# SSD stage: splitting the transposed cumulative sums of the prompt tiles into bf16 parts, and the tensor engine's waits on that work

A Trainium2 kernel in raw Bass, reviewed for correctness before it was run.

## The reference

~~~python
import math
import jax, jax.numpy as jnp
from jax import lax
import numpy as np
D_MODEL = 1024
BATCH = 1
SEQ = 2048
DEPTH = 1
DEC_BATCH = 8
DEC_SEQ = 16
PAST_LEN = 512
CHUNK = 64
D_MIX = 2 * D_MODEL
D_SSM = D_MIX // 2
SSD_HEAD_DIM = 64
N_SSD_HEADS = D_SSM // SSD_HEAD_DIM
N_SSD_GROUPS = 2
D_STATE = 128
CONV_W = 4
CONV_DIM = D_SSM + 2 * N_SSD_GROUPS * D_STATE
D_ATT = D_MIX - D_SSM
ATT_HEAD_DIM = 128
N_ATT_HEADS = D_ATT // ATT_HEAD_DIM
N_KV_HEADS = 2
IDX_HEADS = 8
IDX_DIM = 64
TOPK_MAX = 256
Q_BLOCK = 128
ALPHA = (2.0 * DEPTH) ** 0.25
BETA = (8.0 * DEPTH) ** -0.25
LN_EPS = 1e-5
RMS_EPS = 1e-5
SPLITS = (D_SSM,
          CONV_DIM,
          N_SSD_HEADS,
          N_ATT_HEADS * ATT_HEAD_DIM,
          N_KV_HEADS * ATT_HEAD_DIM,
          N_KV_HEADS * ATT_HEAD_DIM,
          D_ATT,
          IDX_HEADS * IDX_DIM,
          IDX_DIM,
          IDX_HEADS)
D_IN = sum(SPLITS)
kernel_name = 'hybrid_ssd_dsa_streaming_step'
F32 = jnp.float32
def project(x, w_in):
    B, L, _ = x.shape
    h = jnp.einsum('bld,de->ble', x, w_in)
    cuts = np.cumsum(SPLITS)[:-1].tolist()
    z_s, xbc, dtr, q, k, v, z_a, qi, ki, wi = jnp.split(h, cuts, axis=-1)
    q = q.reshape(B, L, N_KV_HEADS, N_ATT_HEADS // N_KV_HEADS, ATT_HEAD_DIM)
    k = k.reshape(B, L, N_KV_HEADS, ATT_HEAD_DIM)
    v = v.reshape(B, L, N_KV_HEADS, ATT_HEAD_DIM)
    qi = qi.reshape(B, L, IDX_HEADS, IDX_DIM)
    return z_s, xbc, dtr, q, k, v, z_a, qi, ki, wi
def alibi_slopes():
    return 2.0 ** (-8.0 * jnp.arange(1, N_ATT_HEADS + 1, dtype=F32) / N_ATT_HEADS)
def causal_dwconv(xbc, conv_prev, conv_w, conv_b):
    L = xbc.shape[1]
    xpad = jnp.concatenate([conv_prev.astype(xbc.dtype), xbc], axis=1)
    out = conv_b + xpad[:, 0:L] * conv_w[0]
    for j in range(1, CONV_W):
        out = out + xpad[:, j:j + L] * conv_w[j]
    return jax.nn.silu(out), xpad[:, -(CONV_W - 1):]
def ssd_scan(x, dt, a_neg, bm, cm, s0, q_len):
    B, L, H, P = x.shape
    G = N_SSD_GROUPS
    R = H // G
    N = bm.shape[-1]
    C = L // q_len
    x = x.reshape(B, C, q_len, G, R, P)
    dt = dt.reshape(B, C, q_len, G, R)
    bm = bm.reshape(B, C, q_len, G, N)
    cm = cm.reshape(B, C, q_len, G, N)
    a = dt * a_neg.reshape(G, R)
    xd = x * dt[..., None]
    acum = jnp.cumsum(a, axis=2)
    causal = jnp.tril(jnp.ones((q_len, q_len), dtype=bool))
    seg = acum[:, :, :, None] - acum[:, :, None, :]
    decay = jnp.exp(jnp.where(causal[:, :, None, None], seg, -jnp.inf))
    cb = jnp.einsum('bcign,bcjgn->bcijg', cm, bm)
    y_diag = jnp.einsum('bcijgr,bcjgrp->bcigrp', cb[..., None] * decay, xd)
    to_end = jnp.exp(acum[:, :, -1:] - acum)
    chunk_states = jnp.einsum('bcjgn,bcjgrp->bcgrpn', bm, xd * to_end[..., None])
    chunk_decay = jnp.exp(acum[:, :, -1])
    def step(s, inp):
        st, dec = inp
        return dec[..., None, None] * s + st, s
    s_final, s_prev = lax.scan(step, s0.reshape(B, G, R, P, N),
                               (jnp.moveaxis(chunk_states, 1, 0), jnp.moveaxis(chunk_decay, 1, 0)))
    s_prev = jnp.moveaxis(s_prev, 0, 1)
    y_off = jnp.einsum('bcign,bcgrpn->bcigrp', cm, s_prev) * jnp.exp(acum)[..., None]
    y = (y_diag + y_off).reshape(B, L, H, P)
    return y, s_final.reshape(B, H, P, N)
def ssd_branch(z, xbc, dt_raw, conv_prev, ssm_prev, q_len,
               conv_w, conv_b, dt_bias, a_log, d_skip, norm_w):
    B, L, _ = z.shape
    xbc, conv_new = causal_dwconv(xbc, conv_prev, conv_w, conv_b)
    xs, bm, cm = jnp.split(xbc, [D_SSM, D_SSM + N_SSD_GROUPS * D_STATE], axis=-1)
    xs = xs.reshape(B, L, N_SSD_HEADS, SSD_HEAD_DIM).astype(F32)
    bm = bm.reshape(B, L, N_SSD_GROUPS, D_STATE).astype(F32)
    cm = cm.reshape(B, L, N_SSD_GROUPS, D_STATE).astype(F32)
    dt = jax.nn.softplus(dt_raw.astype(F32) + dt_bias.astype(F32))
    a_neg = -jnp.exp(a_log.astype(F32))
    y, ssm_new = ssd_scan(xs, dt, a_neg, bm, cm, ssm_prev.astype(F32), q_len)
    y = y + d_skip.astype(F32)[:, None] * xs
    g = y.reshape(B, L, D_SSM) * jax.nn.silu(z.astype(F32))
    g = g.reshape(B, L, N_SSD_GROUPS, D_SSM // N_SSD_GROUPS)
    g = g * lax.rsqrt(jnp.mean(g * g, axis=-1, keepdims=True) + RMS_EPS)
    out = g.reshape(B, L, D_SSM) * norm_w.astype(F32)
    return out.astype(z.dtype), conv_new, ssm_new.astype(ssm_prev.dtype)
def dsa_attend(q, qi, wi, qpos, k_all, v_all, ki_all, k_sel):
    L = k_all.shape[1]
    kpos = jnp.arange(L, dtype=jnp.int32)
    s = jnp.einsum('bqhd,bld->bqhl', qi.astype(F32), ki_all.astype(F32)) * IDX_DIM ** -0.5
    score = jnp.einsum('bqh,bqhl->bql', wi.astype(F32) * IDX_HEADS ** -0.5, jax.nn.relu(s))
    chunk_end = (qpos // CHUNK + 1) * CHUNK - 1
    admissible = kpos[None, :] <= chunk_end[:, None]
    score = jnp.where(admissible[None], score, -jnp.inf)
    top_val, top_idx = lax.top_k(score, k_sel)
    valid = jnp.isfinite(top_val)
    gather = jax.vmap(lambda rows, ids: rows[ids])
    k_g = gather(k_all, top_idx).astype(F32)
    v_g = gather(v_all, top_idx).astype(F32)
    logits = jnp.einsum('bqgrd,bqkgd->bqgrk', q.astype(F32), k_g) * ATT_HEAD_DIM ** -0.5
    dist = jnp.abs(qpos[None, :, None] - top_idx).astype(F32)
    slopes = alibi_slopes().reshape(N_KV_HEADS, N_ATT_HEADS // N_KV_HEADS)
    logits = logits - slopes[None, None, :, :, None] * dist[:, :, None, None, :]
    logits = jnp.where(valid[:, :, None, None, :], logits, -jnp.inf)
    p = jax.nn.softmax(logits, axis=-1)
    out = jnp.einsum('bqgrk,bqkgd->bqgrd', p, v_g)
    return out.astype(q.dtype)
def merge_and_norm(x, y_ssd, y_att, z_att, w_out, ln_g, ln_b):
    B, L, _ = x.shape
    att = y_att.reshape(B, L, D_ATT) * jax.nn.silu(z_att)
    mix = jnp.einsum('ble,ed->bld', jnp.concatenate([y_ssd, att], axis=-1), w_out)
    h = ALPHA * x.astype(F32) + mix.astype(F32)
    mu = jnp.mean(h, axis=-1, keepdims=True)
    hc = h - mu
    var = jnp.mean(hc * hc, axis=-1, keepdims=True)
    y = hc * lax.rsqrt(var + LN_EPS) * ln_g.astype(F32) + ln_b.astype(F32)
    return y.astype(x.dtype)
def setup_inputs(seed: int = 0) -> dict:
    key = jax.random.key(seed)
    ks = jax.random.split(key, 18)
    nrm = jax.random.normal
    dt0 = jnp.exp(jax.random.uniform(ks[9], (N_SSD_HEADS,), minval=math.log(1e-3), maxval=math.log(1e-1)))
    return {
        'x_prompt': nrm(ks[0], (BATCH, SEQ, D_MODEL), F32),
        'x_sample': nrm(ks[1], (DEC_BATCH, DEC_SEQ, D_MODEL), F32),
        'cache_k': nrm(ks[2], (DEC_BATCH, PAST_LEN, N_KV_HEADS, ATT_HEAD_DIM), F32),
        'cache_v': nrm(ks[3], (DEC_BATCH, PAST_LEN, N_KV_HEADS, ATT_HEAD_DIM), F32),
        'cache_kidx': nrm(ks[4], (DEC_BATCH, PAST_LEN, IDX_DIM), F32),
        'state_ssm': 0.1 * nrm(ks[5], (DEC_BATCH, N_SSD_HEADS, SSD_HEAD_DIM, D_STATE), F32),
        'state_conv': nrm(ks[6], (DEC_BATCH, CONV_W - 1, CONV_DIM), F32),
        'w_in': nrm(ks[7], (D_MODEL, D_IN), F32) * D_MODEL ** -0.5,
        'conv_w': nrm(ks[8], (CONV_W, CONV_DIM), F32) * CONV_W ** -0.5,
        'conv_b': 0.01 * nrm(ks[10], (CONV_DIM,), F32),
        'dt_bias': dt0 + jnp.log(-jnp.expm1(-dt0)),
        'a_log': jnp.log(jax.random.uniform(ks[11], (N_SSD_HEADS,), minval=1.0, maxval=16.0)),
        'd_skip': 1.0 + 0.1 * nrm(ks[12], (N_SSD_HEADS,), F32),
        'ssd_norm_w': 1.0 + 0.1 * nrm(ks[13], (D_SSM,), F32),
        'w_out': nrm(ks[14], (D_MIX, D_MODEL), F32) * (D_MIX ** -0.5) * BETA,
        'ln_g': 1.0 + 0.1 * nrm(ks[15], (D_MODEL,), F32),
        'ln_b': 0.01 * nrm(ks[16], (D_MODEL,), F32),
    }
def reference(x_prompt, x_sample, cache_k, cache_v, cache_kidx, state_ssm, state_conv,
              w_in, conv_w, conv_b, dt_bias, a_log, d_skip, ssd_norm_w, w_out, ln_g, ln_b):
    for _layer in range(DEPTH):
        B, S, _ = x_prompt.shape
        z_s, xbc, dtr, q, k_p, v_p, z_a, qi, ki_p, wi = project(x_prompt, w_in)
        conv0 = jnp.zeros((B, CONV_W - 1, CONV_DIM), x_prompt.dtype)
        ssm0 = jnp.zeros((B, N_SSD_HEADS, SSD_HEAD_DIM, D_STATE), state_ssm.dtype)
        y_ssd_p, conv_p, ssm_p = ssd_branch(z_s, xbc, dtr, conv0, ssm0, CHUNK,
                                            conv_w, conv_b, dt_bias, a_log, d_skip, ssd_norm_w)
        k_sel_p = min(TOPK_MAX, S // 4)
        nb = S // Q_BLOCK
        def blocks(a):
            return jnp.moveaxis(a.reshape((B, nb, Q_BLOCK) + a.shape[2:]), 1, 0)
        qpos_p = jnp.arange(S, dtype=jnp.int32).reshape(nb, Q_BLOCK)
        att_p = lax.map(lambda a: dsa_attend(a[0], a[1], a[2], a[3], k_p, v_p, ki_p, k_sel_p),
                        (blocks(q), blocks(qi), blocks(wi), qpos_p))
        att_p = jnp.moveaxis(att_p, 0, 1).reshape(B, S, D_ATT)
        y_prompt = merge_and_norm(x_prompt, y_ssd_p, att_p, z_a, w_out, ln_g, ln_b)
        Bd, T, _ = x_sample.shape
        P = cache_k.shape[1]
        z_s2, xbc2, dtr2, q2, k_s, v_s, z_a2, qi2, ki_s, wi2 = project(x_sample, w_in)
        y_ssd_s, conv_s, ssm_s = ssd_branch(z_s2, xbc2, dtr2, state_conv, state_ssm, T,
                                            conv_w, conv_b, dt_bias, a_log, d_skip, ssd_norm_w)
        k_all = jnp.concatenate([cache_k, k_s], axis=1)
        v_all = jnp.concatenate([cache_v, v_s], axis=1)
        ki_all = jnp.concatenate([cache_kidx, ki_s], axis=1)
        k_sel_s = min(TOPK_MAX, (P + T) // 4)
        qpos_s = P + jnp.arange(T, dtype=jnp.int32)
        att_s = dsa_attend(q2, qi2, wi2, qpos_s, k_all, v_all, ki_all, k_sel_s).reshape(Bd, T, D_ATT)
        y_sample = merge_and_norm(x_sample, y_ssd_s, att_s, z_a2, w_out, ln_g, ln_b)
    return (y_prompt, y_sample, k_p, v_p, ki_p, ssm_p, conv_p, k_s, v_s, ki_s, ssm_s, conv_s)
_drawn_inputs = setup_inputs
def setup_inputs(seed=0):
    import zlib
    import numpy as np
    out = dict(_drawn_inputs(seed))
    spreads = {}
    factors = {'conv_b': 3.419, 'd_skip': 2.823, 'ln_b': 5.74}
    for name, (base, spread) in spreads.items():
        noise = np.random.default_rng([zlib.crc32(name.encode()), seed]).standard_normal(out[name].shape)
        drawn = base * np.exp(spread * noise) if base else spread * noise
        out[name] = __import__('jax').numpy.asarray(drawn.astype(out[name].dtype))
    for name, factor in factors.items():
        out[name] = (out[name] * factor).astype(out[name].dtype)
    return out
~~~

## The kernel before

This version passed the check below.

Parts that the change does not touch are left out, as marked.

~~~python
from contextlib import ExitStack
import numpy as np
import concourse.bass as bass
from concourse import mybir
from concourse.alu_op_type import AluOpType as ALU
F32 = mybir.dt.float32
BF16 = mybir.dt.bfloat16
I32 = mybir.dt.int32
F32R = mybir.dt.float32r
ACT = mybir.ActivationFunctionType
P = 128
D = 1024
SEQ = 2048
NB, NT = 8, 16
PAST = 512
CHUNK = 64
H, HP, NS = 16, 64, 128
DS = H * HP
CONVC = DS + 4 * NS
AH, HD, KVG = 8, 128, 2
IH, ID = 8, 64
TOPK = 256
TOPK_S = (PAST + NT) // 4
LS = PAST + NT
ALPHA = 2.0 ** 0.25
SLOPES = [2.0 ** (-8.0 * h / AH) for h in range(1, AH + 1)]
EPS = 1e-5
BIG = 1e30
FLOOR = -3e38
KT = D // P
TILES = SEQ // P
ST = TILES
TOK = SEQ + P
C_ZS, C_XBC, C_DT, C_Q, C_K, C_V, C_ZA, C_QI, C_KI, C_WI = (
    0, 1024, 2560, 2576, 3600, 3856, 4112, 5136, 5648, 5712)
D_IN = 5720
CUTS = [(c, min(512, TOK - c)) for c in range(0, TOK, 512)]
PARTS = [(0, 0), (1, 0), (0, 1)]
SEL0 = TOPK // P
SEL = [ST] + list(range(SEL0, TILES))
def keys_of(t):
    return LS if t == ST else P * (t + 1)
SOFF = {}
# ... lines 44 to 47 left out
SALL = _o
NSEL = len(SEL)
# ... lines 50 to 56 left out
CONV_ROWS = NB * 3 + 4 + 1
CONV_OPS = 11
# ... lines 59 to 77 left out
SBUF_END = 229344
class Build:
    def __init__(self, nc, ins, outs):
# ... lines 81 to 92 left out
        self.featT = nc.dram_tensor("featT", [22, P, TOK], F32).ap()
        self.gate_s = nc.dram_tensor("gate_s", [TOK, DS], F32).ap()
        self.gate_a = nc.dram_tensor("gate_a", [TOK, DS], F32).ap()
        self.x_tok = nc.dram_tensor("x_tok", [TOK, DS], F32).ap()
        self.y_ssd = nc.dram_tensor("y_ssd", [TOK, DS], F32).ap()
        self.x_parts = nc.dram_tensor("x_parts", [2, P, KT, TOK], F32).ap()
        self.y_att = nc.dram_tensor("y_att", [TOK, DS], F32).ap()
        self.masks = nc.dram_tensor("masks", [P, SALL], BF16).ap()
# ... lines 101 to 114 left out
def semaphores(nc, ctx):
    def sem(name):
        s = ctx.enter_context(nc.semaphore(name))
# ... lines 118 to 120 left out
def stage_index(nc, b):
    with ExitStack() as ctx:
        sem = semaphores(nc, ctx)
        PS, S = b.PS, b.S
        NW = 4 * P + ID + H + IH
        NR = ID + H + IH
# ... lines 127 to 158 left out
        x_st = [nc.alloc_semaphore(name=f"x_st{i}") for i in range(2)]
# ... lines 160 to 162 left out
        ki_st = [nc.alloc_semaphore(name=f"ki_st{i}") for i in range(2)]
# ... lines 164 to 168 left out
        NC = len(CUTS)
# ... lines 170 to 175 left out
        def schedule(turn, part, done, back, unit, keys, params):
# ... lines 177 to 207 left out
            left = left[4 * NB:]
            for i, u in enumerate(units[NC - 1]):
                score(u)
                for v in left[4 * i:4 * i + 4]:
# ... lines 212 to 217 left out
        NU = sum(len(u) for u in units)
        with nc.Block() as block:
            @block.sync
            def _(sp):
# ... lines 222 to 227 left out
                for half in range(2):
                    kk = slice(4 * half, 4 * half + 4)
                    for d, c, n in ((0, C_QI, 4 * P), (4 * P, C_KI, ID), (4 * P + ID, C_DT, H),
                                    (4 * P + ID + H, C_WI, IH)):
# ... lines 232 to 243 left out
            def _(pool):
                def store_keys(j):
# ... lines 246 to 249 left out
                    else:
                        pool.dma_start(b.ki_p[j * 512:(j + 1) * 512, :].rearrange("(n p) d -> p n d", p=P),
                                       kst[:, j % 2, 0:n, :]).then_inc(ki_st[j % 2], 16)
                for c, (c0, w) in enumerate(CUTS):
                    for part, ready in enumerate((x_hi, x_lo)):
                        pool.wait_ge(ready, tiles_of[c][-1] + 1)
                        for j in range(2):
                            pool.dma_start(b.x_parts[part, :, 4 * j:4 * j + 4, c0:c0 + w],
                                           xp(c, part, j, slice(0, w)).bitcast(F32)).then_inc(x_st[c % 2], 16)
                    if c:
                        store_keys(c - 1)
# ... lines 261 to 266 left out
                pool.wait_ge(q_hi, 8 * NC)
                for i, h in enumerate(sample_h):
                    if i >= 2:
                        pool.wait_ge(sim_ready, sample_at[i - 2] + 1)
# ... lines 271 to 278 left out
            def _(pe):
# ... lines 280 to 290 left out
                def part(c, f, k):
# ... lines 292 to 303 left out
                    if n == 0 and k % 4 == 0:
                        pe.wait_ge(w_hi, k // 4 + 1)
                        pe.wait_ge(w_lo, k // 4 + 1)
                    for i, (a, x) in enumerate(PARTS):
                        last = mm(PS[0:mcols, 2 + n % 2, 0:w], wp[a][:, k, f * P:f * P + mcols],
                                  xp(c, x, k // 4, slice(0, w))[:, k % 4, :], start=(k == 0 and i == 0),
                                  stop=(k == KT - 1 and i == 2))
                    if k == KT - 1:
                        last.then_inc(proj, 1)
                def back(j):
                    pe.wait_ge(k_raw, j + 1)
                    wait(pe, ki_out, j)
                    wait(pe, dw_out, j)
                    for i, t in enumerate(tiles_of[j]):
                        last = nc.tensor.transpose(PS[:, 7, i * NR:(i + 1) * NR], kdw[0:NR, i * P:(i + 1) * P],
                                                   b.ident[0:NR, 0:NR])
# ... lines 320 to 363 left out
            def _(act):
                cp = nc.scalar.copy
                def turn(t):
# ... lines 367 to 371 left out
                    for j in range(2):
                        last = cp(xp(c, 0, j, slice((t % 4) * P, (t % 4 + 1) * P)),
                                  PS[:, o + j, :].rearrange("p (k c) -> p k c", c=P))
                    last.then_inc(x_hi, 1)
# ... lines 376 to 379 left out
                def done(c, f):
                    n, w = 5 * c + f, CUTS[c][1]
                    act.wait_ge(proj, n + 1)
                    if f < 4:
                        for r in range(2):
                            q = slice(r * ID, (r + 1) * ID)
                            cp(qs[q, c % 2, 2 * f + r, 0:w], PS[q, 2 + n % 2, 0:w]).then_inc(q_hi, 1)
                    else:
# ... lines 388 to 415 left out
            def _(dve):
                v = nc.vector
                def turn(t):
                    c, o = t // 4, 2 * (t % 2) if t < 4 else 0
                    dve.wait_ge(x_hi, t + 1)
                    cols = slice((t % 4) * P, (t % 4 + 1) * P)
                    for j in range(2):
                        last = v.tensor_tensor(xp(c, 1, j, cols), PS[:, o + j, :].rearrange("p (k c) -> p k c", c=P),
                                               xp(c, 0, j, cols), ALU.subtract)
                    last.then_inc(x_lo, 1)
                    if t == 3:
                        for half in range(2):
                            kk = slice(4 * half, 4 * half + 4)
                            dve.wait_ge(w_hi, half + 1)
                            v.tensor_tensor(wp[1][:, kk, :], raw[:, kk, :], wp[0][:, kk, :], ALU.subtract
                                            ).then_inc(w_lo, 1)
                def done(c, f):
                    n, w = 5 * c + f, CUTS[c][1]
                    if f < 4:
                        for r in range(2):
                            q, other = slice(r * ID, (r + 1) * ID), slice((1 - r) * ID, (2 - r) * ID)
                            dve.wait_ge(q_hi, 2 * (4 * c + f) + r + 1)
                            v.tensor_tensor(qs[other, c % 2, 2 * f + r, 0:w], PS[q, 2 + n % 2, 0:w],
                                            qs[q, c % 2, 2 * f + r, 0:w], ALU.subtract).then_inc(q_lo, 1)
                    else:
                        cols = slice(CUTS[c][0], CUTS[c][0] + w)
                        dve.wait_ge(k_hi, c + 1)
                        for r in range(2):
# ... lines 444 to 446 left out
                def back(j):
                    dve.wait_ge(rows_turned, j + 1)
                    wait(dve, ki_st[j % 2], 16 * (j // 2))
                    n = len(tiles_of[j])
                    ts = slice(tiles_of[j][0], tiles_of[j][-1] + 1)
                    src = PS[:, 7, 0:n * NR].rearrange("p (n c) -> p n c", c=NR)
                    v.tensor_copy(kst[:, j % 2, 0:n, :], src[:, :, 0:ID]).then_inc(ki_out, 1)
# ... lines 454 to 490 left out
def stage_project(nc, b):
    with ExitStack() as ctx:
        sem = semaphores(nc, ctx)
        PS, S = b.PS, b.S
        m = b.map("project", b.work)
        HALF = [(0, 9), (9, TILES + 1)]
        HW = 9 * P
# ... lines 498 to 519 left out
        st_out = [nc.alloc_semaphore(name=f"st_out{i}") for i in range(4)]
        step, counted, sel = sem("step"), sem("counted"), sem("sel")
        SEL_STEPS = 2 + 5 * NSEL
        dt_in, pre_a, pre_v = sem("dt_in"), sem("pre_a"), sem("pre_v")
        mask_st = [sem("mask_st0"), sem("mask_st1")]
        LOWS = [t for t in SEL if SOFF[t] < (SALL + 1) // 2]
# ... lines 526 to 530 left out
        NF = len(fcols)
# ... lines 532 to 536 left out
        LATE = 5 * (HALF[1][1] - HALF[1][0])
        silu_at = [int(4.5 + 3.7 * f) for f in range(NF2)]
        turn_at = [silu_at[f] + 3 for f in range(XF)]
        GRP = [(4 * j, min(4, TILES + 1 - 4 * j)) for j in range(5)]
        silu_before, turned_by = {}, []
        late = 0
        for hf, (t0, t1) in enumerate(HALF):
            for n in range(len(cols)):
                if hf and n >= len(cols) - 5:
# ... lines 546 to 564 left out
        NBLK = len(used)
# ... lines 566 to 576 left out
        with nc.Block() as block:
            @block.sync
            def _(sp):
                def load_x(hf, cuts):
                    t0, t1 = HALF[hf]
                    for k, (c0, w) in enumerate(even_pieces((t1 - t0) * P)):
                        if k not in cuts:
                            continue
# ... lines 585 to 628 left out
            def _(pe):
                r = 0
                for blk in range(NBLK):
# ... lines 632 to 634 left out
                    while r < used[blk]:
# ... lines 636 to 648 left out
                        for k in range(KT):
                            for j, (a, x) in enumerate(PARTS):
                                if kind == "f":
                                    lhsT = wp[a][:, blk % 2, k, (i % 2) * P:(i % 2 + 1) * P]
# ... lines 653 to 735 left out
            def _(dve):
# ... lines 737 to 740 left out
                def counts(before, against, op, into):
                    for j in range(NSEL):
                        if not (isinstance(before, int) and before + j < 2):
                            dve.wait_ge(counted, before + j - 1)
                        L = keys_of(SEL[j])
# ... lines 746 to 804 left out
                for j in range(NSEL):
                    L = keys_of(SEL[j])
# ... lines 807 to 832 left out
def stage_ssd(nc, b):
    with ExitStack() as ctx:
        sem = semaphores(nc, ctx)
        sb = b.map("ssd", b.work)
        PS = b.PS
        NTL = TILES + 1
# ... lines 839 to 845 left out
        seg = at[:, :].rearrange("p (t g h c) -> p t g h c", t=2, g=2, h=8)
        rest = at[:, 0:TOK]
        later = at[:, TOK:TOK + 2 * P].rearrange("p (v c) -> p v c", v=2)
        btok = sb("btok", [P, 2, 2, NS])
# ... lines 850 to 853 left out
        a3 = gz[:, 0:(TILES + 1) * P].rearrange("p (t c) -> p t c", c=P)
        rows3 = sb("rows3", [P, TOK], BF16)
        pick1, pick = sb("pick1", [P, H]), sb("pick", [P, H, P], BF16)
        identb, laterb = sb("identb", [P, P], BF16), sb("laterb", [P, 2, P], BF16)
# ... lines 858 to 875 left out
        r_ready, seg_done, dec_ready, m_ready = sem("r_ready"), sem("seg_done"), sem("dec_ready"), sem("m_ready")
        a_zero, a_thrice, picked, at_ready, split = (sem("a_zero"), sem("a_thrice"), sem("picked"), sem("at_ready"),
                                                     sem("split"))
        yo_ready, yo_used, yd_ready, y_used = sem("yo_ready"), sem("yo_used"), sem("yd_ready"), sem("y_used")
        st_ready, s_new, s_scaled = sem("st_ready"), sem("s_new"), sem("s_scaled")
# ... lines 881 to 891 left out
        def own(p):
            return slice(order[p] * P, (order[p] + 1) * P)
        def bc(ap, n):
            return ap.unsqueeze(2).to_broadcast([P, ap.shape[1], n])
        def heads(ap):
            return ap.rearrange("p (h c) -> p h c", c=HP)
        with nc.Block() as block:
            @block.sync
            def _(sp):
# ... lines 901 to 921 left out
                for i in range(3):
                    sp.wait_ge(l_out, i + 1)
                    cols = slice(512 * i, 512 * (i + 1))
                    sp.dma_start(b.conv_p.rearrange("b j c -> (b j) c")[:, cols], ends[0:3, i, :]).then_inc(l_st, 16)
                    sp.dma_start(b.conv_s.rearrange("b j c -> (b j) c")[:, cols], ends[3:27, i, :]).then_inc(l_st, 16)
# ... lines 927 to 948 left out
            def _(pe):
# ... lines 950 to 963 left out
                def cumulated(p, gr):
                    t = order[p]
                    wait(pe, seg_done, 2 * p + gr)
                    if gr == 0:
                        wait(pe, new_done, 8 * min(p - 2, 8))
                    for q in range(2):
                        mm(PS[:, q, :], identb[:, :], laterb[:, int(t == ST)].unsqueeze(1).to_broadcast([P, 4, P]),
                           start=True, stop=False)
                        for h in range(4):
                            last = mm(PS[:, q, h * P:(h + 1) * P], pick[:, 8 * gr + 4 * q + h, :],
                                      rows3[:, t * P:(t + 1) * P], start=False, stop=(h == 3))
                    last.then_inc(r_ready, 1)
                for i in range(3):
                    for f in range(4 * i, 4 * i + 4):
                        last = nc.tensor.transpose(PS[0:27, 5 + i, f % 4 * P:(f % 4 + 1) * P], b.last3[:, f, :],
                                                   b.ident[:, :])
                    last.then_inc(l_turned, 1)
                pe.wait_ge(a_thrice, 3)
                pe.wait_ge(u_in, 16)
                mm(PS[:, 4, 0:P], a3[:, ST, :], upto[:, 1, :], start=True, stop=True).then_inc(at_ready, 1)
                pe.wait_ge(l_out, 3)
                for t in range(TILES):
                    last = mm(PS[:, (0, 1, 6, 7)[t // 4], (t % 4) * P:(t % 4 + 1) * P], a3[:, t, :], upto[:, 0, :],
                              start=True, stop=True)
                last.then_inc(at_ready, 1)
                for gr in range(2):
                    last = nc.tensor.transpose(PS[:, 5, gr * P:(gr + 1) * P], b.BC[:, gr, ST * P:(ST + 1) * P],
                                               b.ident[:, :])
                last.then_inc(bs_turned, 1)
                def states_turned(k):
                    pe.wait_ge(sn_in[k % 2], 16 * (k // 2 + 1))
                    wait(pe, s_out, k)
                    for q in range(8):
                        last = nc.tensor.transpose(PS[:, 2 + q // 4, (q % 4) * P:(q % 4 + 1) * P],
                                                   sn[:, q, k, :], b.ident[:, :])
                    last.then_inc(s_turned, 1)
                def states_read(k):
                    pe.wait_ge(s_out, k + 1)
                    for gr in range(2):
                        last = mm(PS[:, 4 + gr, :], cpad[:, gr, k, :], sT[:, k % 2, gr * 512:(gr + 1) * 512],
                                  start=(k == 0), stop=(k == NB - 1))
                    if k == NB - 1:
                        last.then_inc(yo_ready, 1)
                def states_new(q):
                    pe.wait_ge(pad, 6)
                    pe.wait_ge(xws_ready, 1)
                    for j in range(2):
                        last = mm(PS[:, j, :], xw_s[:, q * P:(q + 1) * P],
                                  bseq[:, q // 4, 4 * j:4 * j + 4, :].rearrange("p b n -> p (b n)"),
                                  start=True, stop=True)
                    last.then_inc(new_ready, 1)
                states_turned(0)
                pe.wait_ge(split, 2)
                pe.wait_ge(bs_out, 1)
                pe.wait_ge(pad, 3)
                for k in range(NB):
                    if k + 1 < NB:
                        states_turned(k + 1)
                    states_read(k)
                    if k == 1:
                        pe.wait_ge(c_in, 16 * 3)
                        pe.wait_ge(split, 7)
                        pe.wait_ge(picked, 5)
                        head(0)
                        cumulated(0, 0)
                    if k == 2:
                        cumulated(0, 1)
                    if k == 4:
                        pe.wait_ge(split, 10)
                        head(1)
                        cumulated(1, 0)
                pe.wait_ge(pad, 4)
                for q in range(8):
                    last = mm(PS[:, 7, 256 + q * NB:256 + (q + 1) * NB],
                              aexp[:, q * P:(q + 1) * P], seq[:, :], start=True, stop=True)
                last.then_inc(dS_ready, 1)
                for p in range(NTL):
                    t = order[p]
                    if p:
                        pe.wait_ge(s_new, p)
                        for gr in range(2):
                            last = mm(PS[:, 4 + gr, :], b.BC[:, 2 + gr, own(p)], St[:, gr * 512:(gr + 1) * 512],
                                      start=True, stop=True)
                        last.then_inc(yo_ready, 1)
                    if p + 1 < NTL:
                        cumulated(p + 1, 1)
                    pe.wait_ge(x_in[p % 3], 16 * (p // 3 + 1))
                    wait(pe, y_used, p)
                    if p == 0:
                        pe.wait_ge(s_out, NB)
                    for gr in range(2):
                        pe.wait_ge(m_ready, 2 * p + gr + 1)
                        for h in reversed(range(8)):
                            c0, c1 = max(h - 1, 0) * HP, (h + 1) * HP
                            last = mm(PS[:, 2 + gr, c0:c1], seg[:, p % 2, gr, h, :],
                                      x[:, p % 3, 8 * gr * HP + c0:8 * gr * HP + c1], start=True, stop=True)
                        last.then_inc(yd_ready, 1)
                    if 1 <= p <= 8:
                        pe.wait_ge(seg_done, 2 * p + 4)
                        states_new(p - 1)
                    if p:
                        pe.wait_ge(yo_used, p + 1)
                        pe.wait_ge(xw_ready, p)
                        pe.wait_ge(bt_out, p + 1)
                        for gr in range(2):
                            last = mm(PS[:, 4 + gr, :], btok[:, p % 2, gr, :], xw[:, gr * 512:(gr + 1) * 512],
                                      start=True, stop=True)
                        last.then_inc(st_ready, 1)
                    if p + 2 < NTL:
                        head(p + 2)
                        cumulated(p + 2, 0)
                pe.wait_ge(s_new, TILES + 1)
                for q in range(8):
                    last = nc.tensor.transpose(PS[:, q // 4, (q % 4) * P:(q % 4 + 1) * P],
                                               St[:, q * P:(q + 1) * P], b.ident[:, :])
                last.then_inc(fin_turned, 1)
            @block.scalar
            def _(act):
                ac = nc.scalar.activation
                def factors(p):
                    act.wait_ge(cum_out, p + 1)
                    if p >= 3:
                        act.wait_ge(yo_used, p - 2)
                        if p == 3:
                            act.wait_ge(xws_ready, 1)
                        wait(act, xw_ready, p - 3)
                        wait(act, s_scaled, p - 3)
                    ac(ex[:, p % 3, :], e3[:, p % 3, :], ACT.Exp).then_inc(ex_ready, 1)
                    wait(act, st_ready, p - 2)
                    nc.scalar.copy(btok[:, p % 2], PS[:, 7, 0:2 * NS].rearrange("p (g n) -> p g n", g=2)
                                   ).then_inc(bt_out, 1)
                def decays(p):
                    for gr in range(2):
                        act.wait_ge(seg_done, 2 * p + gr + 1)
# ... lines 1098 to 1104 left out
                def skipped(p):
                    act.wait_ge(x_in[p % 3], 16 * (p // 3 + 1))
                    wait(act, y_skip, p - 1)
                    for h in range(H):
                        cols = slice(h * HP, (h + 1) * HP)
                        last = ac(skip[:, p % 2, cols], x[:, p % 3, cols], ACT.Copy, scale=dsk[:, h:h + 1])
                    last.then_inc(sk_ready, 1)
# ... lines 1112 to 1114 left out
                        last = nc.scalar.copy(sT[:, k % 2, j * 512:(j + 1) * 512], PS[:, 2 + j, :])
                    last.then_inc(s_out, 1)
                ac(ln_dt, ln_dt, ACT.Ln).then_inc(ln_ready, 1)
                for i in range(3):
                    act.wait_ge(l_turned, i + 1)
                    nc.scalar.copy(ends[:, i, :], PS[0:27, 5 + i, :]).then_inc(l_out, 1)
                act.wait_ge(bs_turned, 1)
                nc.scalar.copy(btok_s[:], PS[:, 5, 0:2 * NS].rearrange("p (g n) -> p g n", g=2)).then_inc(bs_out, 1)
                for k in range(NB):
                    states_out(k)
                    if k == 2:
                        factors(0)
                    if k == 3:
                        decays(0)
                    if k == 5:
                        factors(1)
                act.wait_ge(k_in, 16)
                skipped(0)
                act.wait_ge(dS_ready, 1)
                ac(decS[:, :, :], PS[:, 7, 256:256 + 8 * NB].rearrange("p (q b) -> p q b", b=NB), ACT.Exp
                   ).then_inc(dS_exp, 1)
                for p in range(NTL):
                    if p + 1 < NTL:
                        decays(p + 1)
                    if p:
                        squares(p - 1)
                    if p + 2 < NTL:
                        factors(p + 2)
                    if p + 1 < NTL:
                        skipped(p + 1)
                squares(NTL - 1)
                act.wait_ge(norm, 2 * NTL)
                ac(b.rstd[:], b.rstd[:], ACT.Ln, scale=2.0 / DS, bias=b.eps[:, :]).then_inc(norm, 1)
                act.wait_ge(norm, 2 * NTL + 1)
                ac(b.rstd[:], b.rstd[:], ACT.Exp, scale=-0.5).then_inc(norm, 1)
            @block.vector
            def _(dve):
                v = nc.vector
                v.memset(a3, 0.0).then_inc(a_zero, 1)
                dve.wait_ge(a_zero, 1)
                for c in (0, 64, 96):
                    v.tensor_copy(a3[:, :, c:c + H], a[:, :, :]).then_inc(a_thrice, 1)
                v.memset(b.eps[:, :], EPS)
                v.memset(St[:, :], 0.0).then_inc(s_new, 1)
                v.tensor_copy(identb[:, :], b.ident[:, :]).then_inc(picked, 1)
                v.tensor_tensor(pick1[:, :], b.ident[:, 0:H], b.ident[:, 64:64 + H], ALU.add).then_inc(picked, 1)
                dve.wait_ge(picked, 2)
                v.tensor_tensor(pick1[:, :], pick1[:, :], b.ident[:, 96:96 + H], ALU.add).then_inc(picked, 1)
                dve.wait_ge(picked, 3)
                v.tensor_copy(pick[:], pick1[:, :].unsqueeze(2).to_broadcast([P, H, P])).then_inc(picked, 1)
                def parts(sums, rows, left, n):
                    v.tensor_copy(rows[:], sums).then_inc(split, 1)
                    dve.wait_ge(split, n + 1)
                    v.tensor_tensor(left[64:P], sums[64:P], rows[64:P], ALU.subtract).then_inc(split, 1)
                    dve.wait_ge(split, n + 2)
                    v.tensor_copy(rows[64:P], left[64:P]).then_inc(split, 1)
                    dve.wait_ge(split, n + 3)
                    v.tensor_tensor(left[96:P], left[96:P], rows[96:P], ALU.subtract).then_inc(split, 1)
                    dve.wait_ge(split, n + 4)
                    v.tensor_copy(rows[96:P], left[96:P]).then_inc(split, 1)
                dve.wait_ge(at_ready, 1)
                parts(PS[:, 4, 0:P], rows3[:, SEQ:TOK], rest[:, SEQ:TOK], 0)
                dve.wait_ge(c_in, 16 * 3)
                v.tensor_copy(laterb[:], later[:]).then_inc(picked, 1)
                dve.wait_ge(at_ready, 2)
                parts(PS[:, :, :].rearrange("p (a b) c -> p a (b c)", b=2)[:, 0:4:3],
                      rows3[:, 0:SEQ].rearrange("p (a c) -> p a c", a=2),
                      rest[:, 0:SEQ].rearrange("p (a c) -> p a c", a=2), 5)
                def cums(p):
                    dve.wait_ge(head_ready, p + 1)
                    wait(dve, ex_ready, p - 2)
                    wait(dve, seg_done, 2 * (p - 2))
                    v.tensor_tensor(neg[:, p % 3, :], ln_dt[:, order[p], :], PS[:, 6, 0:H], ALU.subtract
                                    ).then_inc(cum_in, 1)
                    v.tensor_copy(e3[:, p % 3, H:3 * H], PS[:, 6, 0:2 * H]).then_inc(cum_in, 1)
                    dve.wait_ge(cum_in, 2 * p + 2)
                    v.tensor_tensor(e3[:, p % 3, 0:H], PS[:, 6, H:2 * H], neg[:, p % 3, :], ALU.add
                                    ).then_inc(cum_out, 1)
                def segments(t, gr):
                    dve.wait_ge(r_ready, 2 * t + gr + 1)
                    dve.wait_ge(cum_out, t + 1)
                    wait(dve, yd_ready, 2 * (t - 2) + gr + 1)
                    v.tensor_tensor(seg[:, t % 2, gr], PS[:, 0:2, :].rearrange("p a (h c) -> p (a h) c", c=P),
                                    bc(neg[:, t % 3, 8 * gr:8 * gr + 8], P), ALU.add).then_inc(seg_done, 1)
                def weigh(t, gr):
                    dve.wait_ge(dec_ready, 2 * t + gr + 1)
                    v.tensor_tensor(seg[:, t % 2, gr], seg[:, t % 2, gr],
                                    PS[:, 6, P + gr * P:2 * P + gr * P].unsqueeze(1).to_broadcast([P, 8, P]),
                                    ALU.mult).then_inc(m_ready, 1)
                dve.wait_ge(ln_ready, 1)
                cums(0)
                for gr in range(2):
                    segments(0, gr)
                for gr in range(2):
                    weigh(0, gr)
                cums(1)
                for p in range(NTL):
                    s, more = p % 2, p + 1 < NTL
                    if more:
                        segments(p + 1, 0)
                    dve.wait_ge(yo_ready, p + 1)
                    dve.wait_ge(ex_ready, p + 1)
                    wait(dve, ys_st[s], 16 * (p // 2))
                    wait(dve, norm, 2 * (p - 1))
                    v.tensor_tensor(heads(g[:, s, :]), heads(PS[:, 4:6, :].rearrange("p a c -> p (a c)")),
                                    bc(ex[:, p % 3, H:2 * H], HP), ALU.mult).then_inc(yo_used, 1)
                    if more:
                        segments(p + 1, 1)
                        weigh(p + 1, 0)
                        weigh(p + 1, 1)
                    dve.wait_ge(yo_used, p + 1)
                    dve.wait_ge(yd_ready, 2 * p + 2)
                    v.tensor_tensor(g[:, s, :], g[:, s, :], PS[:, 2:4, :].rearrange("p a c -> p (a c)"), ALU.add
                                    ).then_inc(y_used, 1)
                    if 1 <= p <= 8:
                        q = p - 1
                        dve.wait_ge(dS_exp, 1)
                        dve.wait_ge(new_ready, q + 1)
                        for k in range(NB):
                            v.scalar_tensor_tensor(sn[:, q, k, :], sn[:, q, k, :], decS[:, q, k:k + 1],
                                                   PS[:, k // 4, (k % 4) * NS:(k % 4 + 1) * NS],
                                                   ALU.mult, ALU.add).then_inc(new_done, 1)
                    if p:
                        dve.wait_ge(st_ready, p)
                        dve.wait_ge(s_scaled, p)
                        v.tensor_tensor(St[:, :], St[:, :], PS[:, 4:6, :].rearrange("p a c -> p (a c)"), ALU.add
                                        ).then_inc(s_new, 1)
                    if p + 2 < NTL:
                        cums(p + 2)
                dve.wait_ge(fin_turned, 1)
                for j in range(2):
                    last = v.tensor_copy(fin[:, j * 512:(j + 1) * 512], PS[:, j, :])
                last.then_inc(fin_out, 1)
# ... lines 1248 to 1281 left out
def stage_tail(nc, b):
    with ExitStack() as ctx:
        sem = semaphores(nc, ctx)
        PS = b.PS
# ... lines 1286 to 1288 left out
        NSLOT = 8
        lg = m("lg", [P, NSLOT, SEQ])
        pt = [m("pth", [P, 3, 4, P], F32R), m("ptl", [P, 3, 4, P], F32R)]
        PT_BANK = (4, 5, 7)
        GH = AH // KVG
# ... lines 1294 to 1316 left out
        NU = TILES * KVG
# ... lines 1318 to 1361 left out
        KEYS, VALS, LOGITS, LOW = 0, 32768, 65536, 98304
        PROBS, TURNED, BIAS, TABLE, LATE, FREE = 131072, 147456, 163840, 196608, 204800, 208896
# ... lines 1364 to 1366 left out
        NKB = PAST // P + 1
        LP = NKB * P
        NR = (TILES + 2) // 2
        cuts = even_pieces(LS)
        CW = cuts[0][1]
# ... lines 1372 to 1405 left out
        NTL = TILES + 1
        NK = 2 * DS // P
# ... lines 1408 to 1443 left out
        with nc.Block() as block:
            @block.sync
            def _(sp):
# ... lines 1447 to 1539 left out
                def load_mix(t):
                    own = slice(t * P, (t + 1) * P)
                    wait(sp, turned, 4 * (t - 2))
                    if t == 0:
# ... lines 1544 to 1609 left out
            def _(pool):
                def parts(n):
                    pool.wait_ge(q_in, 16 * (n + 1))
                    if n >= 2:
# ... lines 1614 to 1618 left out
                def make_bias(t):
                    L = keys_of(t)
# ... lines 1621 to 1655 left out
                def new_keys(s):
                    own = slice(s * NT, (s + 1) * NT)
                    wait(pool, s_lg_ready, s - 1)
                    nc.gpsimd.tensor_copy(skp[0][:, :, s % 2, PAST:LS], skn[:, :, own]).then_inc(s_new_hi, 1)
                    pool.wait_ge(s_new_hi, s + 1)
                    nc.gpsimd.tensor_tensor(skp[1][:, :, s % 2, PAST:LS], skn[:, :, own],
                                            skp[0][:, :, s % 2, PAST:LS], ALU.subtract).then_inc(s_new_lo, 1)
                parts(0)
                pool.wait_ge(low_mask, 2)
                pool.wait_ge(d_out, 1)
                make_bias(0)
                make_bias(1)
                parts(1)
                for n in range(NU):
                    if n + 2 < NU:
                        parts(n + 2)
                    if n % 2 and (n + 3) // 2 < TILES:
                        make_bias((n + 3) // 2)
# ... lines 1674 to 1691 left out
            def _(pe):
# ... lines 1693 to 1699 left out
                def piece(hc, i):
# ... lines 1701 to 1708 left out
                    wait(pe, lg_used, k - 1)
                    for e, (d0, dw) in enumerate(pieces(w, 512)):
                        k0 = c0 + d0
                        out = PS[:, 2 * (k % 2) + e, 0:dw]
                        for r, (a, x) in enumerate(PARTS):
                            last = mm(out, qp[x][:, n % 2, j, :], kp[a][:, g, k0:k0 + dw], start=(r == 0),
                                      stop=(r == 2))
# ... lines 1716 to 1725 left out
                def product(n, kb):
                    g, c = n % KVG, block0[n] + kb
                    pe.wait_ge(pt_lo, c + 1)
                    if kb == 0:
                        wait(pe, normed, n)
                    for r, (a, x) in enumerate(PARTS):
                        last = mm(PS[:, 6, :], vp[a][:, kb, g * HD:(g + 1) * HD],
                                  pt[x][:, c % 3].rearrange("p h c -> p (h c)"),
# ... lines 1734 to 1742 left out
                schedule(piece, nothing, block, product, nothing, back)
                both = [PS[:, 2 + i, 0:w] for i, (c0, w) in enumerate(cuts)]
                def turn_keys(s):
                    pe.wait_ge(s_k_in[s % 2], 16 * (s // 2 + 1))
# ... lines 1747 to 1752 left out
                def logits(s):
# ... lines 1754 to 1756 left out
                    for out, (c0, w) in zip(both, cuts):
                        for g in range(KVG):
                            for r, (a, x) in enumerate(PARTS):
                                mm(out, sqp[x][:, s, g, :], skp[a][:, g, s % 2, c0:c0 + w],
                                   start=(g == 0 and r == 0), stop=False)
# ... lines 1762 to 1775 left out
                def values(s):
# ... lines 1777 to 1779 left out
                    for k in range(NKB):
                        for r, (a, x) in enumerate(PARTS):
                            last = mm(PS[:, 6, 0:KVG * HD], spt[x][:, k * P:(k + 1) * P], svp[a][:, s % 2, k, :],
                                      start=(k == 0 and r == 0), stop=(k == NKB - 1 and r == 2))
# ... lines 1784 to 1801 left out
                def row_product(t, d, k):
                    for r, (a, x) in enumerate(PARTS):
                        last = mm(PS[:, 4 + 2 * (t % 2) + d, :], mp[x][:, t % 2, k, :],
                                  w_part(a, k)[:, d * 512:(d + 1) * 512],
# ... lines 1806 to 1962 left out
            def _(dve):
# ... lines 1964 to 1981 left out
                def keys_values(j):
                    for g in range(KVG):
                        cols = slice(512 * j, 512 * (j + 1))
                        dve.wait_ge(kv_hi, 4 * j + g + 1)
                        v.tensor_tensor(kp[1][:, g, cols], lg[:, g, cols], kp[0][:, g, cols], ALU.subtract
# ... lines 1987 to 2030 left out
                R = P // KVG
# ... lines 2032 to 2054 left out
                def scale(t):
                    dve.wait_ge(mix_in[t % 3], 32 * (t // 3 + 1))
                    for gr in range(2):
                        cols = slice(gr * 512, (gr + 1) * 512)
                        v.tensor_scalar(mix[t % 3][:, cols], mix[t % 3][:, cols], b.rstd[:, t, gr:gr + 1], None,
                                        ALU.mult).then_inc(scaled, 1)
# ... lines 2061 to 2107 left out
                for t in range(NTL):
# ... lines 2109 to 2114 left out
                    for d in range(2):
                        dve.wait_ge(proj, 2 * t + d + 1)
                        cols = slice(d * 512, (d + 1) * 512)
                        v.scalar_tensor_tensor(hid[:, s, cols], hid[:, s, cols], ALPHA, PS[:, 4 + 2 * (t % 2) + d, :],
                                               ALU.mult, ALU.add).then_inc(hsum, 1)
# ... lines 2120 to 2132 left out
def build(nc, ins, outs):
    b = Build(nc, ins, outs)
    with ExitStack() as ctx:
        b.PS = ctx.enter_context(nc.psum_tensor("PS", [P, 8, 512], F32))
# ... lines 2137 to 2157 left out
_INS = ['x_prompt', 'x_sample', 'cache_k', 'cache_v', 'cache_kidx', 'state_ssm', 'state_conv', 'w_in', 'conv_w',
        'conv_b', 'dt_bias', 'a_log', 'd_skip', 'ssd_norm_w', 'w_out', 'ln_g', 'ln_b']
_OUTS = [(1, SEQ, D), (NB, NT, D), (1, SEQ, KVG, HD), (1, SEQ, KVG, HD), (1, SEQ, ID), (1, H, HP, NS), (1, 3, CONVC),
# ... lines 2161 to 2184 left out
def kernel(**inputs):
# ... lines 2186 to 2189 left out
    for name, a in [(n, np.ascontiguousarray(inputs[n])) for n in _INS] + list(constants().items()):
        arrays[f"in_{name}"] = a
        ins[name] = nc.dram_tensor(f"in_{name}", a.shape, mybir.dt.from_np(a.dtype), kind="ExternalInput").ap()
    outs = [nc.dram_tensor(f"out_{i}", s, F32, kind="ExternalOutput").ap() for i, s in enumerate(_OUTS)]
# ... lines 2194 to 2197 left out
~~~

## The change

The cumulative sums of the sixteen prompt tiles lie in PSUM banks 0, 1, 6 and 7 and are split into three bf16 parts in `rows3`. The change replaces the single strided pass over all four banks by two contiguous passes of eight tiles each, banks 0 and 1 first and then banks 6 and 7. Each pass has its own base in the `split` count, and the tensor engine's wait for the complete rows moves from 10 to 15.

~~~diff
--- before.py
+++ after.py
@@ -1028,9 +1028,9 @@
                         cumulated(0, 0)
                     if k == 2:
                         cumulated(0, 1)
                     if k == 4:
-                        pe.wait_ge(split, 10)
+                        pe.wait_ge(split, 15)
                         head(1)
                         cumulated(1, 0)
                 pe.wait_ge(pad, 4)
                 for q in range(8):
@@ -1176,11 +1176,12 @@
                 parts(PS[:, 4, 0:P], rows3[:, SEQ:TOK], rest[:, SEQ:TOK], 0)
                 dve.wait_ge(c_in, 16 * 3)
                 v.tensor_copy(laterb[:], later[:]).then_inc(picked, 1)
                 dve.wait_ge(at_ready, 2)
-                parts(PS[:, :, :].rearrange("p (a b) c -> p a (b c)", b=2)[:, 0:4:3],
-                      rows3[:, 0:SEQ].rearrange("p (a c) -> p a c", a=2),
-                      rest[:, 0:SEQ].rearrange("p (a c) -> p a c", a=2), 5)
+                for i, bank in enumerate((0, 6)):
+                    own_tiles = slice(i * 8 * P, (i + 1) * 8 * P)
+                    parts(PS[:, bank:bank + 2, :].rearrange("p a c -> p (a c)"), rows3[:, own_tiles],
+                          rest[:, own_tiles], 5 * (i + 1))
                 def cums(p):
                     dve.wait_ge(head_ready, p + 1)
                     wait(dve, ex_ready, p - 2)
                     wait(dve, seg_done, 2 * (p - 2))
~~~

## The check

The check is the build for the chip, then a run in the instruction-level simulator with its race detector on. The run must end, and the outputs must be finite and agree with the reference within bounds. The ways it can end:

A. it passes
B. a data race: two accesses to the same memory (SBUF, PSUM or DRAM) that nothing orders, a PSUM bank conflict among them
C. a semaphore race: a wait that different increments can meet, or an increment or clear that is not ordered with a wait and can change what the wait sees
D. deadlock or hang: instructions wait on each other for ever, whether the build finds the cycle, the simulator stops, or the run times out
E. NaN or inf turns up in an output or on the way
F. wrong values: finite, but they differ from the reference by more than the check allows
G. a read of memory that was never written or still holds another tile's data, or an access out of bounds
H. the build refuses the kernel: no space, an operand or instruction that the hardware rules do not allow, or a check of the builder such as low-precision accumulation
I. the chip stops the program with an error

## The review, before the run

**Counts on `split`.** Each call of `parts` gives five increments, and its inner waits run from `n + 1` to `n + 4`.
- The sample tile uses base 0 and gives 1 to 5.
- The loop passes `5 * (i + 1)`, so banks 0 and 1 give 6 to 10 and banks 6 and 7 give 11 to 15.
- All increments come from one in-order engine, so no wait can be met by the wrong one.

**Waits on `split` by the tensor engine.** There are three: 2, 7 and now 15.
- `pe.wait_ge(split, 2)` frees bank 4, which held the sample sums. Increments 1 and 2 are the two readers of `sums`. Safe.
- `pe.wait_ge(split, 15)` precedes `cumulated(1, 0)`, which reads `rows3` for a prompt tile. All of `rows3` is final by then. Safe.
- `pe.wait_ge(split, 7)` at `k == 1` is unchanged, although the meaning of 7 has changed.

**Bank release at `k == 1`, the place that deserves the least trust.** Inside `parts`, `sums` is read by the first and second instructions only: `v.tensor_copy(rows[:], sums)` and the subtract on `sums[64:P]`. In the old code those were increments 6 and 7 and covered banks 0, 1, 6 and 7 together. `split >= 7` therefore released all four banks.

Now 6 and 7 cover banks 0 and 1 only. Banks 6 and 7 are read by the instructions that give 11 and 12.

After the wait for 7 the tensor engine runs `head(0)` and `cumulated(0, 0)`.
- `cumulated` writes `PS[:, q, :]` for q = 0 and 1. Those banks are released, and the sample's `rows3` columns were final at 5. Safe.
- The body of `head` is not shown, but its readers are. `cums` waits on `head_ready` and reads `PS[:, 6, 0:H]` and `PS[:, 6, 0:2 * H]`. `weigh` reads `PS[:, 6, P + gr * P:...]`, and `factors` copies `PS[:, 7, 0:2 * NS]`. So `head(0)` writes bank 6, and by all appearances bank 7.

**Search for another ordering edge.**
- `picked >= 5` is the `laterb` copy, which comes before the vector engine's wait for `at_ready` 2.
- `c_in` is a DMA count.
- `s_out` comes from the scalar engine, whose state copies need only `s_turned`.
- No shown vector instruction increments `pad`.
- Waits inside `head` of the kind `wait(pe, ..., p - k)` ask nothing at p = 0.

Nothing ties `head(0)` to increments 11 and 12.

**Timing.** After 7 the vector engine still has three instructions of 1024 columns for the first half, roughly a microsecond each. Only then does it open bank 6. The tensor engine needs only to pass the wait to write there. The Trainium skill's PSUM page adds that two engines in one bank and quadrant collide even at different columns. If the write lands first, some of the sums of prompt tiles 8 to 15 are overwritten, so wrong rows would follow too. The race detector should object first to the unordered write and read.

**Other checks.**
- Layout: banks 0 and 1 hold tiles 0 to 7, and banks 6 and 7 hold tiles 8 to 15, by `(0, 1, 6, 7)[t // 4]`. The slices `i * 8 * P` match, and each operand is 1024 columns wide on both sides. Safe.
- `rest` aliases `seg`. The writes at 7, 9, 12 and 14 are each awaited by the vector engine, and `segments` first waits for `cum_out`, which a later instruction of the same engine increments. Safe.
- Deadlock: the vector engine reaches 15 needing only `at_ready` 2 and `c_in`, both ahead of the loop over `k`. Safe.
- Operand rules: contiguous PSUM reads over two banks are simpler than the strided form that built before. Safe.
- Numerics: the same three-way split is applied to the same elements.

Chances: A 4%, B 90%, C 1%, D 1%, E 1%, F 2%, G 1%, H 0%, I 0%.

Forecast: B

## The result

The version failed with a data race.

~~~text
PsumBankConflict: PSUM bank conflict (core 0): DVE READ(PS) and the earlier PE WRITE(PS) both use PSUM bank 6, partitions 0-31, and nothing orders them: the earlier instruction is PE instruction #8171 and engine DVE is only synchronized with PE instructions through #8138. Two engines may not access one 2048-byte PSUM bank within the same 32-partition quadrant at the same time, reads included and whether or not their bytes overlap (here partitions 0-127 on PE and 0-127 on DVE): the bank is one single-ported RAM per partition and the hardware does not arbitrate. On trn2 the NEFF runs to completion and NRT reports TRAINIUM_NC_ERROR_TYPE_PSUM_COLLISION (NRT_EXEC_COMPLETED_WITH_ERR, code 1004), a colliding read can return corrupted data and a colliding Activation or DVE write is mostly dropped; measured for every pairing of a PE write, an Activation read or write and a DVE read or write in one block, clean across quadrants and across banks. Order the two with a semaphore wait, or put them on different banks. (neuron-cc's scheduler fences such pairs, in a pass concourse does not run; Tile serializes the accesses to each PSUM bank.)
Prior Instruction I-15962 :  PE Matmult out=[dt.float32@PS_set+3200:[[4096, 128], [1, 128]]] in=[dt.float32@all_S_54_set+15176:[[17552, 128], [1, 128]], dt.float32@all_S_54_set+10824:[[17552, 128], [1, 128]]] start_tensor_calc=True stop_tensor_calc=True tile_size=(128, 128) tile_position=(0, 0) 
Current Instruction I-17717 : DVE TensorCopy out=[dt.bfloat16@ssd_rows3_15716_set+1024:[[2176, 128], [1, 1024]]] in=[dt.float32@PS_set+3072:[[4096, 128], [1, 1024]]]  update:S[split]++1
~~~

## The repair

A later version passed the same check. Against the failing version:

~~~diff
--- before.py
+++ after.py
@@ -1016,26 +1016,26 @@
                 pe.wait_ge(split, 2)
                 pe.wait_ge(bs_out, 1)
                 pe.wait_ge(pad, 3)
                 for k in range(NB):
                     if k + 1 < NB:
                         states_turned(k + 1)
                     states_read(k)
                     if k == 1:
                         pe.wait_ge(c_in, 16 * 3)
-                        pe.wait_ge(split, 7)
+                        pe.wait_ge(split, 9)
                         pe.wait_ge(picked, 5)
                         head(0)
                         cumulated(0, 0)
                     if k == 2:
                         cumulated(0, 1)
                     if k == 4:
-                        pe.wait_ge(split, 15)
+                        pe.wait_ge(split, 12)
                         head(1)
                         cumulated(1, 0)
                 pe.wait_ge(pad, 4)
                 for q in range(8):
                     last = mm(PS[:, 7, 256 + q * NB:256 + (q + 1) * NB],
                               aexp[:, q * P:(q + 1) * P], seq[:, :], start=True, stop=True)
                 last.then_inc(dS_ready, 1)
                 for p in range(NTL):
                     t = order[p]
@@ -1156,37 +1156,41 @@
                     v.tensor_copy(a3[:, :, c:c + H], a[:, :, :]).then_inc(a_thrice, 1)
                 v.memset(b.eps[:, :], EPS)
                 v.memset(St[:, :], 0.0).then_inc(s_new, 1)
                 v.tensor_copy(identb[:, :], b.ident[:, :]).then_inc(picked, 1)
                 v.tensor_tensor(pick1[:, :], b.ident[:, 0:H], b.ident[:, 64:64 + H], ALU.add).then_inc(picked, 1)
                 dve.wait_ge(picked, 2)
                 v.tensor_tensor(pick1[:, :], pick1[:, :], b.ident[:, 96:96 + H], ALU.add).then_inc(picked, 1)
                 dve.wait_ge(picked, 3)
                 v.tensor_copy(pick[:], pick1[:, :].unsqueeze(2).to_broadcast([P, H, P])).then_inc(picked, 1)
-                def parts(sums, rows, left, n):
-                    v.tensor_copy(rows[:], sums).then_inc(split, 1)
+                def parts(pairs, n):
+                    for sums, r, l in pairs:
+                        v.tensor_copy(r, sums).then_inc(split, 1)
+                    for i, (sums, r, l) in enumerate(pairs):
+                        dve.wait_ge(split, n + i + 1)
+                        v.tensor_tensor(l[64:P], sums[64:P], r[64:P], ALU.subtract).then_inc(split, 1)
+                def finer(cols, n):
+                    dve.wait_ge(split, n)
+                    v.tensor_copy(rows3[64:P, cols], rest[64:P, cols]).then_inc(split, 1)
                     dve.wait_ge(split, n + 1)
-                    v.tensor_tensor(left[64:P], sums[64:P], rows[64:P], ALU.subtract).then_inc(split, 1)
+                    v.tensor_tensor(rest[96:P, cols], rest[96:P, cols], rows3[96:P, cols], ALU.subtract).then_inc(split, 1)
                     dve.wait_ge(split, n + 2)
-                    v.tensor_copy(rows[64:P], left[64:P]).then_inc(split, 1)
-                    dve.wait_ge(split, n + 3)
-                    v.tensor_tensor(left[96:P], left[96:P], rows[96:P], ALU.subtract).then_inc(split, 1)
-                    dve.wait_ge(split, n + 4)
-                    v.tensor_copy(rows[96:P], left[96:P]).then_inc(split, 1)
+                    v.tensor_copy(rows3[96:P, cols], rest[96:P, cols]).then_inc(split, 1)
                 dve.wait_ge(at_ready, 1)
-                parts(PS[:, 4, 0:P], rows3[:, SEQ:TOK], rest[:, SEQ:TOK], 0)
+                own_s, low, high = slice(SEQ, TOK), slice(0, 8 * P), slice(8 * P, SEQ)
+                parts([(PS[:, 4, 0:P], rows3[:, own_s], rest[:, own_s])], 0)
+                finer(own_s, 2)
                 dve.wait_ge(c_in, 16 * 3)
                 v.tensor_copy(laterb[:], later[:]).then_inc(picked, 1)
                 dve.wait_ge(at_ready, 2)
-                for i, bank in enumerate((0, 6)):
-                    own_tiles = slice(i * 8 * P, (i + 1) * 8 * P)
-                    parts(PS[:, bank:bank + 2, :].rearrange("p a c -> p (a c)"), rows3[:, own_tiles],
-                          rest[:, own_tiles], 5 * (i + 1))
+                parts([(PS[:, b0:b0 + 2, :].rearrange("p a c -> p (a c)"), rows3[:, cols], rest[:, cols])
+                       for b0, cols in ((0, low), (6, high))], 5)
+                finer(slice(0, SEQ), 9)
                 def cums(p):
                     dve.wait_ge(head_ready, p + 1)
                     wait(dve, ex_ready, p - 2)
                     wait(dve, seg_done, 2 * (p - 2))
                     v.tensor_tensor(neg[:, p % 3, :], ln_dt[:, order[p], :], PS[:, 6, 0:H], ALU.subtract
                                     ).then_inc(cum_in, 1)
                     v.tensor_copy(e3[:, p % 3, H:3 * H], PS[:, 6, 0:2 * H]).then_inc(cum_in, 1)
                     dve.wait_ge(cum_in, 2 * p + 2)
                     v.tensor_tensor(e3[:, p % 3, 0:H], PS[:, 6, H:2 * H], neg[:, p % 3, :], ALU.add
~~~

## Which parts matter

Each of these was run through the same check:

- only the part of the repair at lines 1025 to 1025 (from `pe.wait_ge(split, 7)`) of the failing version: failed with a data race ("PsumBankConflict: PSUM bank conflict (core 0): PE WRITE(PS) and the earlier DVE READ(PS) both use PSUM bank 6, partitions 0-31, and nothing orders them: the earlier instruction is DVE instruction #1305 and engine PE is only synchronized with DVE instructions through #1303. Two engines may not access one 2048-byte PSUM bank within the same 32-partition quadrant at the same time, reads included and whether or not their bytes overlap (here partitions 0-127 on DVE and 0-127 on PE): the bank is one single-ported RAM per partition and the hardware does not arb")
- only the part of the repair at lines 1032 to 1032 (from `pe.wait_ge(split, 15)`) of the failing version: failed with a data race, as before
- the repair without its part at lines 1025 to 1025 (from `pe.wait_ge(split, 7)`) of the failing version: failed with a data race ("PsumBankConflict: PSUM bank conflict (core 0): PE WRITE(PS) and the earlier DVE READ(PS) both use PSUM bank 6, partitions 64-95, and nothing orders them: the earlier instruction is DVE instruction #1303 and engine PE is only synchronized with DVE instructions through #1301. Two engines may not access one 2048-byte PSUM bank within the same 32-partition quadrant at the same time, reads included and whether or not their bytes overlap (here partitions 64-127 on DVE and 0-127 on PE): the bank is one single-ported RAM per partition and the hardware does not a")
- the repair without its part at lines 1032 to 1032 (from `pe.wait_ge(split, 15)`) of the failing version: deadlocked ("DeadlockException: Deadlock detected! / simulate(): machine quiescent with 14 timeline(s) still parked — deadlock: /   core 0 I-15770: parked on SemWait { wait: SyncWait { sync_type: semaphore, id: 203, ant_name: Some("g_ready"), wait_mode: sem_ge_imm, wait_value: Some(1), wait_reg: None }, receive_overhead_ns: 0 }")

## Why

**The fault.** The tensor engine's line `pe.wait_ge(split, 7)` at `k == 1` was left as it was, while the change altered what the count 7 stands for.

In `parts`, the PSUM source `sums` is read twice: by `v.tensor_copy(rows[:], sums)` and by the subtract on `sums[64:P]`. Before the change, one call with base 5 read banks 0, 1, 6 and 7 in increments 6 and 7, so a count of 7 released all four banks.

After the change there are two calls:
- base 5: banks 0 and 1 are read in increments 6 and 7; 8 to 10 work in SBUF only;
- base 10: banks 6 and 7 are read in increments 11 and 12.

A count of 7 now releases banks 0 and 1 only. The tensor engine then runs `head(0)`, which writes bank 6, while the vector engine may still have increments 8 to 12 to do.

**The message.** A bank holds 512 columns.
- The vector read at `PS_set+3072` over 1024 columns is banks 6 and 7. Its output at `rows3` offset 1024 is `own_tiles` for `i = 1`. It is the instruction that gives increment 11.
- The write at `PS_set+3200` is bank 6, column 128, 128 wide, the place `weigh` reads for `gr = 0`.
- If #8138 is the last matmul before `at_ready` 2 and waits are not numbered, then 2 + 8 + 8 + 2 + 8 + 2 = 30 transposes and matmuls lead to #8168. #8171 is then the third instruction of `head(0)`.

By `(t % 4) * P`, those columns held the sums of tile 9. The write came before the only copy of them, so this is also an overwrite of live data.

**The repair.** `parts` now takes both pairs and does all PSUM reads first: copies at 6 and 7, subtracts at 8 and 9. `finer` does the SBUF work at 10, 11 and 12. The wait of 9 then stands after the last read of all four banks. This is a real ordering and cures the fault.

The runs show that neither the wait of 9 at line 1025 nor the reordering cures the fault without the other:
- Line 1025 alone fails. In the failing order 9 is still an SBUF step of the pass for banks 0 and 1, before banks 6 and 7 are read. PE is synchronized through DVE #1303 and meets #1305, two instructions later, which fits increments 9 and 11.
- The repair without line 1025 fails too. It names partitions 64-127 on DVE and #1303 against #1301, which fits the subtract at 9 after a wait for 7.

**Line 1032** has nothing to do with the race. The old 15 was correct for fifteen increments, and line 1032 alone fails as before. The repair has only twelve increments, so the wait must fall to 12.

Without it the run deadlocks. In code order the wait for 15 stands before `head(1)`, and all twelve increments stand before `cums(0)`. The tensor engine waits for increments that no instruction will give, and `cums(1)` in turn waits for `head_ready`. The printed line shows only one parked timeline, on `g_ready`.

The sample tile's calls are a rewrite with the same five increments.

**Not settled.** Keeping the failing vector code and raising line 1025 to 12 should also order the reads; not run. The body of `head` is left out, so whether bank 7 was hit as well is not shown.

## On a chip

Yes, it can do harm, depending on when the two accesses fall. The Trainium skill's PSUM page says that a tensor-engine write and a vector read in one bank and quadrant at the same time raise a collision error, and that the colliding read mostly gets wrong data. By the code, even without overlap in time, a write that lands first leaves tile 9's sums lost before they are copied.

## The review in hindsight

The forecast was right, and the cause was the one named. The deciding step was to number the two readers of `sums` and carry the numbers over to the wait that the change did not touch: "Banks 6 and 7 are read by the instructions that give 11 and 12", against a wait still at 7. It then inferred from the readers `cums` and `weigh` that `head(0)` writes bank 6, although the body of `head` is left out. The tool confirmed both the bank and the copy at increment 11.

The review also looked for another edge from 11 and 12 to `head(0)` and found none in the code shown. It left open which access would land first; in the run the write did. Its figure of about a microsecond per instruction was not shown by any run and was not needed. No real flaw.

## What to carry to other kernels

When one producer step is split into several, or its steps are reordered, list every wait on its semaphore and work out again which instruction each waited value now stands for. A value may mean "data complete" for one waiter and "source bank free" for another; here only the first was renumbered. Count per PSUM bank to the last reader, since two engines may not access one bank and quadrant at the same time, even at different columns. When the total number of increments falls, check the other way too: a wait above the new total never ends.
